# A change to a kernel

A Trainium2 kernel in Tile for eight cores. Each change is traced through the code before it is run; then its result is given, and at the end why.

## The reference

~~~python
import jax, jax.numpy as jnp
from jax import lax
import numpy as np
D_MODEL = 1024
BATCH = 1
SEQ = 1024
DEPTH = 1
N_META = 16
ROPE_THETA = 10000.0
EPS = 1e-6
BLOCK_Q = 128
MLA_HEADS = 8
MLA_Q_RANK = 256
MLA_KV_RANK = 128
MLA_NOPE_DIM = 64
MLA_ROPE_DIM = 32
MLA_QK_DIM = MLA_NOPE_DIM + MLA_ROPE_DIM
MLA_V_DIM = 64
DSA_HEADS = 8
DSA_HEAD_DIM = 64
IDX_HEADS = 8
IDX_DIM = 64
TOPK_MAX = 256
MIX_WIDTH = MLA_HEADS * MLA_V_DIM + DSA_HEADS * DSA_HEAD_DIM
IN_SIZES = (MLA_Q_RANK, MLA_KV_RANK, MLA_ROPE_DIM,
            DSA_HEADS * DSA_HEAD_DIM, DSA_HEADS * DSA_HEAD_DIM, DSA_HEADS * DSA_HEAD_DIM,
            IDX_HEADS * IDX_DIM, IDX_DIM, IDX_HEADS)
C_IN = sum(IN_SIZES)
D_FF_RAW = -(-8 * D_MODEL // 3)
D_FF = -(-D_FF_RAW // 256) * 256
kernel_name = 'hybrid_mla_dsa_meta_layer'
def rmsnorm(x, g):
    x32 = x.astype(jnp.float32)
    y = x32 * lax.rsqrt(jnp.mean(x32 * x32, axis=-1, keepdims=True) + EPS)
    return (y * g.astype(jnp.float32)).astype(x.dtype)
def rope(x, pos):
    half = x.shape[-1] // 2
    inv = jnp.power(ROPE_THETA, -jnp.arange(half, dtype=jnp.float32) / half)
    ang = pos.astype(jnp.float32)[:, None] * inv[None, :]
    cos = jnp.cos(ang)[:, None, :]
    sin = jnp.sin(ang)[:, None, :]
    x32 = x.astype(jnp.float32)
    x1, x2 = x32[..., :half], x32[..., half:]
    return jnp.concatenate([x1 * cos - x2 * sin, x2 * cos + x1 * sin], axis=-1).astype(x.dtype)
def to_blocks(a):
    b, tp = a.shape[0], a.shape[1]
    return a.reshape((b, tp // BLOCK_Q, BLOCK_Q) + a.shape[2:]).swapaxes(0, 1)
def from_blocks(a):
    a = a.swapaxes(0, 1)
    return a.reshape((a.shape[0], a.shape[1] * a.shape[2]) + a.shape[3:])
def causal_block_attention(q, k, v):
    tp = q.shape[1]
    scale = q.shape[-1] ** -0.5
    kpos = jnp.arange(tp)
    def one_block(args):
        qb, blk = args
        qpos = blk * BLOCK_Q + jnp.arange(BLOCK_Q)
        s = jnp.einsum('bqhd,bkhd->bhqk', qb, k, preferred_element_type=jnp.float32) * scale
        s = jnp.where((kpos[None, :] <= qpos[:, None])[None, None], s, -jnp.inf)
        p = jax.nn.softmax(s, axis=-1).astype(v.dtype)
        return jnp.einsum('bhqk,bkhd->bqhd', p, v)
    out = lax.map(one_block, (to_blocks(q), jnp.arange(tp // BLOCK_Q)))
    return from_blocks(out)
def indexed_sparse_attention(q, k, v, q_idx, k_idx, w_idx, topk):
    tp = q.shape[1]
    scale = q.shape[-1] ** -0.5
    idx_scale = IDX_DIM ** -0.5
    kpos = jnp.arange(tp)
    def one_block(args):
        qb, qib, wib, blk = args
        qpos = blk * BLOCK_Q + jnp.arange(BLOCK_Q)
        causal = kpos[None, :] <= qpos[:, None]
        logits = jnp.einsum('bqhd,bkd->bqhk', qib, k_idx, preferred_element_type=jnp.float32) * idx_scale
        score = jnp.einsum('bqh,bqhk->bqk', wib.astype(jnp.float32), jax.nn.relu(logits))
        score = jnp.where(causal[None], score, -jnp.inf)
        _, sel = lax.top_k(score, topk)
        valid = sel <= qpos[None, :, None]
        k_sel = jax.vmap(lambda kb, ib: kb[ib])(k, sel)
        v_sel = jax.vmap(lambda vb, ib: vb[ib])(v, sel)
        s = jnp.einsum('bqhd,bqkhd->bhqk', qb, k_sel, preferred_element_type=jnp.float32) * scale
        s = jnp.where(valid[:, None], s, -jnp.inf)
        p = jax.nn.softmax(s, axis=-1).astype(v.dtype)
        return jnp.einsum('bhqk,bqkhd->bqhd', p, v_sel)
    out = lax.map(one_block, (to_blocks(q), to_blocks(q_idx), to_blocks(w_idx), jnp.arange(tp // BLOCK_Q)))
    return from_blocks(out)
def hybrid_mixer(u, pos, topk, w_in, q_norm_g, w_uq, kv_norm_g, w_ukv, w_o):
    b, tp, _ = u.shape
    proj = u @ w_in
    splits = [int(v) for v in np.cumsum(IN_SIZES)[:-1]]
    c_q, c_kv, k_r, q_s, k_s, v_s, q_i, k_i, w_i = jnp.split(proj, splits, axis=-1)
    q = (rmsnorm(c_q, q_norm_g) @ w_uq).reshape(b, tp, MLA_HEADS, MLA_QK_DIM)
    q_mla = jnp.concatenate([q[..., :MLA_NOPE_DIM], rope(q[..., MLA_NOPE_DIM:], pos)], axis=-1)
    kv = (rmsnorm(c_kv, kv_norm_g) @ w_ukv).reshape(b, tp, MLA_HEADS, MLA_NOPE_DIM + MLA_V_DIM)
    k_rope = rope(k_r[:, :, None, :], pos)
    k_mla = jnp.concatenate([kv[..., :MLA_NOPE_DIM],
                             jnp.broadcast_to(k_rope, (b, tp, MLA_HEADS, MLA_ROPE_DIM))], axis=-1)
    v_mla = kv[..., MLA_NOPE_DIM:]
    o_mla = causal_block_attention(q_mla, k_mla, v_mla)
    q_s = rope(q_s.reshape(b, tp, DSA_HEADS, DSA_HEAD_DIM), pos)
    k_s = rope(k_s.reshape(b, tp, DSA_HEADS, DSA_HEAD_DIM), pos)
    v_s = v_s.reshape(b, tp, DSA_HEADS, DSA_HEAD_DIM)
    q_i = rope(q_i.reshape(b, tp, IDX_HEADS, IDX_DIM), pos)
    k_i = rope(k_i[:, :, None, :], pos)[:, :, 0, :]
    w_i = w_i * (IDX_HEADS ** -0.5)
    o_dsa = indexed_sparse_attention(q_s, k_s, v_s, q_i, k_i, w_i, topk)
    o = jnp.concatenate([o_mla.reshape(b, tp, MLA_HEADS * MLA_V_DIM),
                         o_dsa.reshape(b, tp, DSA_HEADS * DSA_HEAD_DIM)], axis=-1)
    return o @ w_o
def swiglu(u, w_gate, w_up, w_down):
    return (jax.nn.silu(u @ w_gate) * (u @ w_up)) @ w_down
def setup_float32(seed: int = 0) -> dict:
    key = jax.random.key(0)
    ks = jax.random.split(key, 16)
    f32 = jnp.float32
    def w(k, shape, fan_in):
        return jax.random.normal(k, shape, f32) * (fan_in ** -0.5)
    def g(k, shape):
        return 1.0 + 0.02 * jax.random.normal(k, shape, f32)
    return {
        'x': jax.random.normal(ks[0], (BATCH, SEQ, D_MODEL), f32),
        'meta_tokens': jax.random.normal(ks[1], (N_META, D_MODEL), f32),
        'attn_norm_g': g(ks[2], (DEPTH, D_MODEL)),
        'w_in': w(ks[3], (DEPTH, D_MODEL, C_IN), D_MODEL),
        'mla_q_norm_g': g(ks[4], (DEPTH, MLA_Q_RANK)),
        'w_uq': w(ks[5], (DEPTH, MLA_Q_RANK, MLA_HEADS * MLA_QK_DIM), MLA_Q_RANK),
        'mla_kv_norm_g': g(ks[6], (DEPTH, MLA_KV_RANK)),
        'w_ukv': w(ks[7], (DEPTH, MLA_KV_RANK, MLA_HEADS * (MLA_NOPE_DIM + MLA_V_DIM)), MLA_KV_RANK),
        'w_o': w(ks[8], (DEPTH, MIX_WIDTH, D_MODEL), MIX_WIDTH),
        'ffn_norm_g': g(ks[9], (DEPTH, D_MODEL)),
        'w_gate': w(ks[10], (DEPTH, D_MODEL, D_FF), D_MODEL),
        'w_up': w(ks[11], (DEPTH, D_MODEL, D_FF), D_MODEL),
        'w_down': w(ks[12], (DEPTH, D_FF, D_MODEL), D_FF),
        'final_norm_g': g(ks[13], (D_MODEL,)),
    }
def reference_float32(x, meta_tokens, attn_norm_g, w_in, mla_q_norm_g, w_uq, mla_kv_norm_g, w_ukv, w_o,
              ffn_norm_g, w_gate, w_up, w_down, final_norm_g):
    b, seq, _ = x.shape
    topk = min(TOPK_MAX, seq // 4)
    meta = jnp.broadcast_to(meta_tokens[None].astype(x.dtype), (b, N_META, D_MODEL))
    h = jnp.concatenate([meta, x], axis=1)
    t = h.shape[1]
    tp = -(-t // BLOCK_Q) * BLOCK_Q
    h = jnp.pad(h, ((0, 0), (0, tp - t), (0, 0)))
    pos = jnp.arange(tp, dtype=jnp.int32)
    for l in range(DEPTH):
        h = h + hybrid_mixer(rmsnorm(h, attn_norm_g[l]), pos, topk, w_in[l], mla_q_norm_g[l], w_uq[l],
                             mla_kv_norm_g[l], w_ukv[l], w_o[l])
        h = h + swiglu(rmsnorm(h, ffn_norm_g[l]), w_gate[l], w_up[l], w_down[l])
    h = rmsnorm(h, final_norm_g)
    return h[:, N_META:t]
_drawn_inputs = setup_float32
def setup_float32(seed=0):
    import zlib
    import numpy as np
    out = dict(_drawn_inputs(seed))
    spreads = {}
    factors = {'attn_norm_g': 5.028,
     'mla_q_norm_g': 8.0,
     'mla_kv_norm_g': 8.0,
     'ffn_norm_g': 3.887,
     'final_norm_g': 2.744}
    for name, (base, spread) in spreads.items():
        noise = np.random.default_rng([zlib.crc32(name.encode()), seed]).standard_normal(out[name].shape)
        drawn = base * np.exp(spread * noise) if base else spread * noise
        out[name] = __import__('jax').numpy.asarray(drawn.astype(out[name].dtype))
    for name, factor in factors.items():
        out[name] = (out[name] * factor).astype(out[name].dtype)
    return out
def setup_inputs():
    return {k: jnp.asarray(v).astype(jnp.bfloat16) for k, v in setup_float32(0).items()}
def reference(**inputs):
    out = reference_float32(**{k: v.astype(jnp.float32) for k, v in inputs.items()})
    return jax.tree.map(lambda v: v.astype(jnp.bfloat16), out)
~~~

## The kernel

This version passes the check below. Parts that the changes do not touch are left out, as marked.

~~~python
import ml_dtypes
import numpy as np
import concourse.bass as bass
from concourse import mybir
from concourse.libnrt import PhysicalAddress, get_dma_mask_from_physical, logical_to_physical_core_id
F32 = mybir.dt.float32
BF16 = mybir.dt.bfloat16
F16 = mybir.dt.float16
I32 = mybir.dt.int32
ALU = mybir.AluOpType
AF = mybir.ActivationFunctionType
AX = mybir.AxisListType
# ... lines 13 to 19 stand in the diff
    def cs(pos, half):
        inv = np.power(np.float32(10000.0), -np.arange(half, dtype=np.float32) / np.float32(half)).astype(np.float32)
        ang = (pos.astype(np.float32)[:, None] * inv[None, :]).astype(np.float32).astype(np.float64)
        return np.cos(ang), np.sin(ang)
    def rows(pos):
# ... lines 25 to 41 stand in the diff
    return main, meta
def kernel(tc, ins, outs):
    nc = tc.nc
    V, S, G, T, SY = nc.vector, nc.scalar, nc.gpsimd, nc.tensor, nc.sync
    x = ins["x"]
    w_in = ins["w_in"][0].rearrange("(k p) c -> p k c", p=128)
    tabs = _tables()
    t_main = nc.inline_tensor(tabs[0], name="tmain")
    t_meta = nc.inline_tensor(tabs[1], name="tmeta")
    t_eyeb = nc.inline_tensor(np.eye(128).astype(ml_dtypes.bfloat16), name="teyeb")
    t_eyeh = nc.inline_tensor(np.eye(128).astype(np.float16), name="teyeh")
    pid = SY.partition_id()
# ... lines 54 to 64 left out
    ):
        def f4(shape, dt=F32):
            return pf4.tile(shape, dt, name="f4", tag="f4")
        def f2(shape, dt=F32):
            return pf2.tile(shape, dt, name="f2", tag="f2")
        def b2(shape, dt=F16):
            return pb2.tile(shape, dt, name="b2", tag="b2")
        def W(shape):
            return pw.tile(shape, BF16, name="W", tag="W")
        def big(dt=F32, n=1024):
            return psb.tile([128, n], dt, name="big", tag="big")
        def sm(dt=F32, n=512):
            return pss.tile([128, n], dt, name="sm", tag="sm")
        def ac(dt=F32, n=512):
            return pss.tile([128, n], dt, name="ac", tag="ac")
        SYNC = mybir.DependencyInfo(mybir.DependencyClass.Sync, mybir.DependencyReason.DATA)
        def gate(dma, after):
# ... lines 82 to 88 stand in the diff
        g8 = cst.tile([8, 128], BF16, name="g8")
        w_ki = wt.tile([128, 8, 72], BF16, name="w_ki")
        w_qi = W([128, 8, 512])
        gkv = cst.tile([128, 128], BF16, name="gkv")
        gq = cst.tile([128, 256], BF16, name="gq")
        w_kvr = wt.tile([128, 8, 160], BF16, name="w_kvr")
        w_cqq = W([128, 3584])
        w_cq = w_cqq[:, 0:2048].rearrange("p (k c) -> p k c", k=8)
        w_uq = w_cqq[:, 2048:3584].rearrange("p (k c) -> p k c", k=2)
        w_ukv = wt.tile([128, 1024], BF16, name="w_ukv")
        SY.dma_start(out=xb[:], in_=x.rearrange("o (i c) d -> (o c) i d", c=8)[bass.ds(pid, 1), :, :].rearrange("o i d -> (o i) d"))
        SY.dma_start(out=w_ki[:], in_=w_in[:, :, 2464:2536])
        S.dma_start(out=eyeb[:], in_=t_eyeb[:, :])
        S.dma_start(out=g8[:], in_=ins["attn_norm_g"][0].rearrange("(k p) -> k p", p=128))
        S.dma_start(out=xmb[:], in_=ins["meta_tokens"][:, :])
# ... lines 104 to 106 left out
        S.activation(out=warm[:], in_=mhalf[:], func=AF.Square)
        SY.dma_start(out=tm[:], in_=t_main[bass.ds(pid, 1), :, :].rearrange("o i d -> (o i) d"))
        S.dma_start(out=eyeh[:], in_=t_eyeh[:, :])
        S.dma_start(out=tmm[:], in_=t_meta[:, :])
        for q in range(2):
            SY.dma_start(out=w_qi[:, :, 256 * q:256 * q + 256], in_=w_in[:, :, 1952 + 256 * q:2208 + 256 * q])
        SY.dma_start(out=w_kvr[:], in_=w_in[:, :, 256:416])
        S.dma_start(out=gkv[:], in_=ins["mla_kv_norm_g"][0:1, :].to_broadcast([128, 128]))
        S.dma_start(out=gq[:], in_=ins["mla_q_norm_g"][0:1, :].to_broadcast([128, 256]))
        SY.dma_start(out=w_cq, in_=w_in[:, :, 0:256])
        w_ks, w_vs, w_qs = W([128, 8, 512]), W([128, 8, 512]), W([128, 8, 512])
        gf = cst.tile([128, 1024], BF16, name="gf")
        gfin = cst.tile([128, 1024], BF16, name="gfin")
        junk = wk.tile([128, 1040], BF16, name="junk")
        junk2 = wk.tile([128, 1040], BF16, name="junk2")
# ... lines 122 to 124 left out
        st = cst.tile([128, 64], F32, name="st")
        stm = cst.tile([16, 16], F32, name="stm")
# ... lines 127 to 132 left out
        KIV = pw.tile([128, 2, 8, 256], F16, name="KIV", tag="W")
        KI, KV = KIV[:, 0], KIV[:, 1]
        KR = cst.tile([128, 8, 128], F16, name="KR")
        KS = pw.tile([128, 8, 512], F16, name="KS", tag="W")
        VS = W([128, 8, 512])
        w_o = [W([128, 4, 1024]) for _ in range(2)]
        kiM = cst.tile([128, 2, 16], F16, name="kiM")
        kvM = cst.tile([128, 256], F16, name="kvM")
        krM = cst.tile([128, 128], F16, name="krM")
        ksM = cst.tile([128, 4, 16], F16, name="ksM")
        vsM = cst.tile([128, 512], BF16, name="vsM")
        kiL = wk.tile([128, 256], F16, name="kiL")
        kvL = wk.tile([128, 256], F16, name="kvL")
        krL = wk.tile([128, 128], F16, name="krL")
        ksL = wk.tile([128, 512], F16, name="ksL")
        vsL = wk.tile([128, 512], BF16, name="vsL")
        qiT = wk.tile([128, 8, 128], F16, name="qiT", tag="qi2")
        cqT = wk.tile([128, 2, 128], F16, name="cqT")
        qT = wk.tile([128, 4, 8, 32], F16, name="qT")
        qaT = wk.tile([128, 4, 8, 32], F16, name="qaT")
        qsT = wk.tile([128, 4, 4, 2, 32], F16, name="qsT")
# ... lines 154 to 165 stand in the diff
            trig = cc.last_trigger
            cc.wait_inc(cc.sems[slot], 16, acquire=[dst])
            return trig
        SHUF = "R (b j) f -> S (R j) b f"
        G.memset(onesf[:], 1.0)
        dio = f4([128, 8, 8, 16], I32)
        G.iota(dio[:], pattern=[[128, 8], [1, 8], [8, 16]], base=0, channel_multiplier=-8)
        G.tensor_copy(sel[:], eyeb[:].rearrange("p (g q) -> p g q", g=4).unsqueeze(2).to_broadcast([128, 4, 4, 32]))
        pg = ac(BF16, 1024)
# ... lines 175 to 181 left out
        S.activation(out=junk[:, 0:1024], in_=xb[:], func=AF.Square, accum_out=st[:, 0:1])
# ... lines 183 to 190 left out
        def scaled_pe(r, n):
            V.tensor_scalar(out=diag[0:n, 0:n], in0=eyeh[0:n, 0:n], scalar1=r, scalar2=None, op0=ALU.mult)
            pr = ac()
            T.matmul(pr[:, 0:n], lhsT=onesf[0:n, :], rhs=diag[0:n, 0:n], start=True, stop=True)
            return pr
        def scaled(pr, src, n, lo):
            V.tensor_tensor(out=uf[:, :, lo:lo + n], in0=src, in1=pr[:, 0:n].unsqueeze(1).to_broadcast([128, 8, n]), op=ALU.mult)
        def proj(ps, w, lo, hi, both=False, meta=False, ks=range(8)):
            m = slice(128, 144) if meta else slice(0, 128)
            us = [uh, ul] if both else [uf]
            for k in ks:
                for j, u in enumerate(us):
                    T.matmul(ps, lhsT=u[:, k, m], rhs=w[:, k, lo:hi], start=(k == 0 and j == 0), stop=(k == 7 and j == len(us) - 1))
        def rope(out, src, nh, d, r, np_=128, tab=None, off=0, eng=None, add=None):
            tab = tm if tab is None else tab
            eng = eng or V
            h = d // 2
            o = off
            cos = tab[0:np_, o:o + d].unsqueeze(1).to_broadcast([np_, nh, d])
            ns = tab[0:np_, o + d:o + d + h].unsqueeze(1).to_broadcast([np_, nh, h])
            ps_ = tab[0:np_, o + d + h:o + 2 * d].unsqueeze(1).to_broadcast([np_, nh, h])
            A = f2([128, 512])
            B = f2([128, 512])
            Av = A[0:np_, 0:nh * d].rearrange("p (n d) -> p n d", n=nh)
            Bv = B[0:np_, 0:nh * d].rearrange("p (n d) -> p n d", n=nh)
            def mul(o_, i_, t_):
                if r is None:
                    eng.tensor_tensor(out=o_, in0=i_, in1=t_, op=ALU.mult)
                else:
                    eng.scalar_tensor_tensor(out=o_, in0=i_, scalar=r, in1=t_, op0=ALU.mult, op1=ALU.mult)
            mul(Av, src, cos)
            mul(Bv[:, :, 0:h], src[:, :, h:d], ns)
# ... lines 223 to 228 stand in the diff
            eng.tensor_copy(d[0:np_, 0:2, :], rb)
            eng.tensor_tensor(out=d[0:np_, 2:4, :], in0=rb, in1=d[0:np_, 0:2, :], op=ALU.subtract)
            return d
        def ki_T(d, np_, dst):
            p2 = sm(F16, 1024)
            dv = d[0:np_].rearrange("p a b -> p (a b)")
            for j in range(2):
                T.transpose(p2[:, j * np_:(j + 1) * np_], dv[:, j * 128:(j + 1) * 128], eyeh[0:np_, 0:np_])
            S.copy(out=dst, in_=p2[:, 0:2 * np_])
        def kv_a(ps, np_, meta, tab, so=2):
            ss = (stm if meta else st)
            S.activation(out=junk[0:np_, 0:128], in_=ps[0:np_, 0:128], func=AF.Square, accum_out=ss[0:np_, so:so + 1])
            kr = wk2.tile([128, 32], F32, name="krs")
            S.copy(out=kr[0:np_, :], in_=ps[0:np_, 128:160])
            r = wk2.tile([128, 32], F16, name="krr")
            rstd(ss[0:np_, so + 1:so + 2], ss[0:np_, so:so + 1], 128, np_)
            rope(r[0:np_, :].unsqueeze(1), kr[0:np_, :].unsqueeze(1), 1, 32, None, np_, tab, 128, eng=G)
            return r
        def kv_b(ps, np_, meta, dr, so=2):
            ss = (stm if meta else st)
            V.scalar_tensor_tensor(out=dr[0:np_, :], in0=ps[0:np_, 0:128], scalar=ss[0:np_, so + 1:so + 2], in1=gkv[0:np_, :], op0=ALU.mult, op1=ALU.mult)
        def kv_T(r, np_, dt, dr):
            p2 = sm(F16, 1024)
            T.transpose(p2[:, 0:np_], dr[0:np_, :], eyeh[0:np_, 0:np_])
            T.transpose(p2[64:96, 128:128 + np_], r[0:np_, :], eyeh[0:np_, 0:np_])
            S.copy(out=dt[:, 0:np_], in_=p2[:, 0:np_])
            S.copy(out=dt[64:96, 128:128 + np_], in_=p2[64:96, 128:128 + np_])
# ... lines 256 to 263 left out
        def qi_T(qd, hf):
            p2 = ac(F16, 1024)
            for h in range(4):
                T.transpose(p2[:, h * 128:(h + 1) * 128], qd[:, h, :], eyeh[:])
            S.copy(out=qiT[:, hf * 4:hf * 4 + 4, :].rearrange("p a b -> p (a b)"), in_=p2[:, 0:512])
        pmt = ac(BF16, 1024)
        for k in range(8):
            T.transpose(pmt[:, k * 16:(k + 1) * 16], xmb[:, k * 128:(k + 1) * 128], eyeb[0:16, 0:16])
        pki = sm()
# ... lines 273 to 278 stand in the diff
        ki_T(kd, 128, kiL[:])
        s_ki = send(0, KI, kiL[:])
        gate(SY.dma_start(out=w_uq, in_=ins["w_uq"][0].rearrange("(k p) c -> p k c", p=128)), s_ki)
        gate(SY.dma_start(out=w_ukv[:], in_=ins["w_ukv"][0]), s_ki)
        gate(SY.dma_start(out=w_ks[:], in_=w_in[:, :, 928:1440]), s_ki)
# ... lines 284 to 291 stand in the diff
        V.tensor_copy(uh[:, :, 128:144], tmt[:])
        V.tensor_tensor(out=ul[:, :, 128:144], in0=tmt[:], in1=uh[:, :, 128:144], op=ALU.subtract)
        G.memset(kvL[:], 0.0)
# ... lines 295 to 310 stand in the diff
        def KB(t, c0):
            return t[:, :, c0:c0 + 128].rearrange("p r (b j) -> p b r j", j=16)
        KIv = [KB(KI, 0), KB(KI, 128)]
        def idx_mm(h):
            pb = big()
            for half in range(2):
                for t in range(2):
                    T.matmul(pb[:, half * 512:(half + 1) * 512], lhsT=qiT[:, h, :], rhs=KIv[t][:, half * 4:half * 4 + 4], start=(t == 0), stop=(t == 1))
            return pb
        def idx_acc(h, pb):
            rl = f4([128, 1024])
            S.activation(out=rl[:], in_=pb[:], func=AF.Relu)
# ... lines 323 to 326 left out
        X = {}
# ... lines 328 to 332 left out
        def ff_load(n, after=None):
# ... lines 334 to 345 left out
        def c0():
            X["pc"] = ac()
            proj(X["pc"][:, 0:256], w_cq, 0, 256)
        def p0():
            S.activation(out=junk[:, 0:256], in_=X["pc"][:, 0:256], func=AF.Square, accum_out=st[:, 4:5])
            rstd(st[:, 5:6], st[:, 4:5], 256)
        def c1():
            X["pkv"] = sm()
            proj(X["pkv"][:, 0:160], w_kvr, 0, 160)
            qi_T(qd1, 1)
        def p1():
            X["krr"] = kv_a(X["pkv"], 128, False, tm)
# ... lines 358 to 431 stand in the diff
                cpo[h - 1]()
            idx_acc(h, pb)
            cpe[h]()
        Pb = []
        for par in range(2):
            row = []
            for g in range(4):
                n = 256 * (g + 1)
                t = wk.tile([128, n + 128], BF16, name=f"P{par}{g}")
                G.memset(t[:, n + 16:n + 128], 0.0)
# ... lines 442 to 475 left out
        def mla_oe(t):
            hg, g, p2 = t["hg"], t["g"], t["po"]
# ... lines 478 to 496 left out
        def dsa_od(t):
# ... lines 498 to 502 left out
            else:
                S.mul(out=ov, in_=iv, mul=t["su"])
        def dsa_oe(t):
            hg, g, p2 = t["hg"], t["g"], t["po"]
            for b in range(2):
                iv = p2[64 * b:64 * b + 64, 0:128].rearrange("p (a b q) -> p a b q", a=2, b=2)[:, :, b, :]
                (V.tensor_copy if t["last"] else S.copy)(out=oT[64 * b:64 * b + 64, 4 + 2 * hg:6 + 2 * hg, 32 * g:32 * g + 32], in_=iv)
        tiles = []
        for kind in range(2):
            for g in (3, 2, 1, 0):
                for hg in range(2):
                    n_ = len(tiles)
# ... lines 515 to 526 stand in the diff
                tiles[8 * kind + hg]["m9"] = m9[:, hg, :]
                tiles[8 * kind + hg]["n9"] = n2[:, hg:hg + 1]
        def s_S(t):
            t["ps"] = ac() if t["last"] else big()
            (dsa_s if t["kind"] else mla_s)(t["ps"], t["hg"], t["g"])
            if t["g"] < 3:
                (dsa_m if t["kind"] else mla_m)(t["ps"][:, t["n"]:t["n"] + 16], t["hg"], t["g"])
        def s_max(t):
            n = t["n"]
            if t["g"] < 3:
                V.tensor_reduce(out=t["nm"], in_=t["ps"][:, 0:n + 16], axis=AX.X, op=ALU.max, negate=True)
# ... lines 538 to 547 left out
        def s_sum(t):
            if t["g"] == 3:
                V.tensor_tensor(out=t["su"], in0=t["su"], in1=t["su2"], op=ALU.add)
            V.reciprocal(t["su"], t["su"])
        def s_T(t):
            nb = t["nb"]
            split = [nb] if nb <= 5 else [(nb + 1) // 2, nb // 2]
            t["pp"] = []
            i0 = 0
            for ns in split:
                pp = sm(BF16, 1024)
                for i in range(ns):
                    b = i0 + i
                    T.transpose(pp[:, i * 128:(i + 1) * 128], t["P"][:, b * 128:b * 128 + 128], eyeb[:])
                t["pp"].append((pp, i0, ns))
                i0 += ns
        def s_Te(t, k, eng):
            if k == 0:
                t["pT"] = wk2.tile([128, 9, 128], BF16, name="pT")
            if k < len(t["pp"]):
                pp, i0, ns = t["pp"][k]
                (S.copy if eng is S else V.tensor_copy)(out=t["pT"][:, i0:i0 + ns, :].rearrange("p a b -> p (a b)"), in_=pp[:, 0:ns * 128])
        def s_PV(t):
            (dsa_pv if t["kind"] else mla_pv)(t)
        def s_od(t):
            (dsa_od if t["kind"] else mla_od)(t)
        def s_O(t):
            t["po"] = sm(BF16, 1024)
# ... lines 576 to 618 stand in the diff
            V.scalar_tensor_tensor(out=o8[:], in0=o8[:], scalar=1.0, in1=v8[:], op0=ALU.mult, op1=ALU.mult, accum_out=tv[:, 6:7])
            V.tensor_scalar(out=tv[:, 6:7], in0=tv[:, 6:7], scalar1=-1.0e29, scalar2=None, op0=ALU.max)
            V.tensor_scalar(out=dmask[:], in0=score[:], scalar1=tv[:, 6:7], scalar2=NEG, op0=ALU.is_lt, op1=ALU.mult)
        def meta_cols(w):
            ps = sm()
            for k in range(8):
                for q in range(4):
                    T.matmul(ps[32 * q:32 * q + 32, 0:128], lhsT=uf[:, k, 128:160], rhs=w[:, k, 128 * q:128 * q + 128], start=(k == 0), stop=(k == 7), tile_position=(0, 32 * q))
            return ps
        def ks_proj():
            pks = ac()
            proj(pks[:], w_ks, 0, 512)
            ksr = f2([128, 512])
            S.copy(out=ksr[:], in_=pks[:])
            X["ksq"] = b2([128, 8, 64])
            rope(X["ksq"][:], ksr[:].rearrange("p (n d) -> p n d", n=8), 8, 64, None, eng=G)
        def vs_proj():
            pvs = ac()
            proj(pvs[:], w_vs, 0, 512)
            S.copy(out=vsL[:], in_=pvs[:])
            X["s_vs"] = send(4, VS[:], vsL[:], SHUF, sizes={"b": 8})
# ... lines 640 to 691 left out
        def acc_sq(half, so):
# ... lines 693 to 695 left out
            else:
                V.scalar_tensor_tensor(out=st[:, so:so + 1], in0=st[:, so + 1:so + 2], scalar=1.0 / 1024, in1=st[:, so:so + 1], op0=ALU.mult, op1=ALU.add)
                G.tensor_tensor(out=st[:, so:so + 1], in0=st[:, so:so + 1], in1=mhalf[:], op=ALU.pow)
        def half_proj(fin, w):
            ps = []
            def a():
                ps.append(ac())
                proj(ps[0][:], w, 0, 512, ks=range(4))
            def b():
                proj(ps[0][:], w, 0, 512, ks=range(4, 8))
                fin(ps[0])
            return a, b
        qs_a, qs_b = half_proj(qs_fin, w_qs)
# ... lines 709 to 745 stand in the diff
                s_exp(tiles[i + 1])
            if i:
                s_O(tiles[i - 1])
                s_oe(tiles[i - 1])
            s_PV(t)
# ... lines 751 to 756 stand in the diff
        out_proj(1, [4, 5])
        s_O(tiles[15])
        s_oe(tiles[15])
        cc_cm.__exit__(None, None, None)
        def rows_T(half):
            p2 = sm(BF16, 1024)
            for k in range(4):
                T.transpose(p2[:, k * 128:(k + 1) * 128], hg[:, half * 512 + k * 128:half * 512 + (k + 1) * 128], eyeb[:])
            (V.tensor_copy if half else S.copy)(out=hgT[:, 4 * half:4 * half + 4, :].rearrange("p a b -> p (a b)"), in_=p2[:, 0:512])
# ... lines 766 to 769 left out
        S.activation(out=warm[:], in_=tiles[15]["su"], func=AF.Silu)
# ... lines 771 to 774 left out
        V.tensor_scalar(out=diag[:], in0=eyeh[:], scalar1=st[:, 20:21], scalar2=None, op0=ALU.mult)
# ... lines 776 to 787 left out
        def ff_act(i):
            b0, nb = groups_ff[i]
            pg, pu = pgu.pop(i)
# ... lines 791 to 808 left out
        S.copy(out=Rb[:], in_=pr[:, 0:128])
# ... lines 810 to 827 left out
        S.mul(out=yo[:, 0:512], in_=y[:], mul=st[:, 24:25])
        V.scalar_tensor_tensor(out=yo[:, 512:1024], in0=acc[1][:, 0:512], scalar=st[:, 24:25], in1=gfin[:, 512:1024], op0=ALU.mult, op1=ALU.mult)
        o_v = outs[0][0].rearrange("(i r) d -> i r d", r=8)
        SY.dma_start(out=o_v[:, 0, :], in_=yo[:])
        ms.__exit__(None, None, None)
        with tc.collective(replica_groups=groups, shared_outs=[e[:] for e in every], sems=3) as c2:
            for arm in tc.SwitchCoreId([ET.Pool], n=128):
# ... lines 835 to 838 left out
                if rank == 0:
                    c2.wait_entry_barrier(synchronizes=[])
                for i, (c0, c1) in enumerate(pieces):
                    if rank:
                        c2.remote_dma(every[i][:, rank - 1, :], yo[:, c0:c1], remote_sem=c2.sems[i], pid=to.pnc, routing_id=to.rid, dma_engine_mask=masks[rank])
                    else:
                        c2.wait_inc(c2.sems[i], sum(m.bit_count() for m in masks[1:]), acquire=[every[i][:]])
            for i, (c0, c1) in enumerate(pieces):
                SY.dma_start(out=o_v[:, 1:8, c0:c1], in_=every[i][:])
~~~

## The check

Each version is built for the chip and then run in the instruction-level simulator with its race detector on. The run must end, and the outputs must be finite and agree with the reference within bounds. A version can fail by a data race, a semaphore race, a deadlock, NaN or inf, wrong values, a read of memory that it has not written, or a refusal by the build. The simulator fills memory that was never written with NaN and refuses most reads of bytes that still belong to an earlier tile. Tile gives a tile its slot at its first write; tiles of one tag take their slots in the order in which the code first writes them, while other ready work may be reordered; a deadlock over slots is found when the kernel is built. The race detector takes semaphore waits and drains, with what follows from them, as order. Queue order serves between TensorE's matmuls and transposes, except in the row-tile case below; on another engine it does not order a compute instruction's write after an earlier compute instruction's read, whatever the distance. It also counts as data races, when nothing orders them, two engines on one PSUM bank and 32-partition quadrant, reads included; two matmuls from different row tiles of one tiling mode into one bank and quadrant; and two Pool instructions in which different Q7 cores both read or both write the same 16 partitions, the cores being counted from each operand's start partition. A wait on an engine's compute instruction covers its earlier compute instructions. Most reads of SBUF or PSUM bytes last written under another tensor's name are refused, padding included.

## Change 1, to the kernel above

~~~diff
--- before.py
+++ after.py
@@ -13,7 +13,7 @@
 NEG = -1.0e30
 EPS = 1e-6
 NCORE = 8
-NROUND = 7
+NROUND = 11
 def input_shard_spec():
     return {}
 def _tables():
@@ -25,17 +25,11 @@
         c, s = cs(pos, 32)
         c16, s16 = cs(pos, 16)
         return np.concatenate([c, c, -s, s, c16, c16, -s16, s16], axis=1)
-    main = np.zeros((NCORE, 128, 320), np.float32)
+    main = np.zeros((NCORE, 128, 256), np.float32)
     for c in range(NCORE):
         main[c, :, :192] = rows(16 + 8 * np.arange(128) + c)
         main[c, :, 192] = c
-        main[c, :, 240:248] = np.arange(1, 9)
-        sz = [2.0 / 3.0 ** (n + 1) for n in range(NROUND)]
-        main[c, :, 256:258] = (1 + sz[0], -(1 + 2 * sz[0]))
-        for n in range(NROUND):
-            main[c, :, 258 + 2 * n:260 + 2 * n] = (sz[n], -sz[n])
-            d = (0.0, sz[n]) if n == NROUND - 1 else (sz[n + 1] - sz[n], 2 * (sz[n] - sz[n + 1]))
-            main[c, :, 288 + 2 * n:290 + 2 * n] = d
+        main[c, :, 240:248] = np.arange(1, 9) - 0.5
     meta = np.zeros((128, 256), np.float32)
     for q in range(4):
         meta[32 * q:32 * q + 16, :192] = rows(np.arange(16))
@@ -82,7 +76,7 @@
             tc.add_manual_dep(dma.ins, after.ins.name, SYNC, reason="queue order")
         xb = cst.tile([128, 1024], BF16, name="xb")
         xmb = f2([16, 1024], BF16)
-        tm = cst.tile([128, 320], F32, name="tm")
+        tm = cst.tile([128, 256], F32, name="tm")
         tmm = cst.tile([128, 256], F32, name="tmm")
         eyeb = cst.tile([128, 128], BF16, name="eyeb")
         eyeh = cst.tile([128, 128], F16, name="eyeh")
@@ -154,12 +148,13 @@
         wukT = wk.tile([64, 8, 128], BF16, name="wukT", tag="wk2")
         score = wk.tile([128, 1040], F32, name="score")
         mask = cst.tile([128, 1024], BF16, name="mask")
+        mask2 = cst.tile([128, 1024], BF16, name="mask2")
         sel = cst.tile([128, 4, 4, 32], BF16, name="sel")
         groups = [list(range(8))]
         cc_cm = tc.collective(replica_groups=groups, shared_outs=[KIV[:], KR[:], KS[:], VS[:]], sems=5)
         cc = cc_cm.__enter__()
         ET = mybir.EngineType
-        ms = tc.manual_schedule(engines={ET.PE, ET.DVE, ET.Activation})
+        ms = tc.manual_schedule(engines={ET.PE, ET.DVE, ET.Activation, ET.Pool})
         ms.__enter__()
         def send(slot, dst, src, pat="R p f -> S p R f", **kw):
             cc.remote_dma_broadcast_einops(dst, src, remote_sem=cc.sems[slot], repeat=pat, **kw)
@@ -223,6 +218,7 @@
             mul(Bv[:, :, h:d], src[:, :, 0:h], ps_)
             (add or eng).tensor_tensor(out=out, in0=Av, in1=Bv, op=ALU.add)
         G.tensor_scalar(out=mask[:], in0=dio[:].rearrange("p a b c -> p (a b c)"), scalar1=tm[:, 192:193], scalar2=NEG, op0=ALU.is_gt, op1=ALU.mult)
+        G.tensor_scalar(out=mask2[:], in0=mask[:], scalar1=2.0, scalar2=None, op0=ALU.add)
         def split_hl(r, np_, eng):
             d = wk2.tile([128, 4, 64], F16, name="kid")
             rb = r[0:np_, :].unsqueeze(1).to_broadcast([np_, 2, 64])
@@ -273,6 +269,8 @@
         proj(pki[:, 0:72], w_ki, 0, 72, both=True)
         pq0 = ac()
         proj(pq0[:, 0:256], w_qi, 0, 256, both=True, ks=range(4))
+        junkm = f2([16, 1024], BF16)
+        S.activation(out=junkm[:], in_=xmb[:], func=AF.Square, accum_out=stm[:, 0:1])
         kir = wk2.tile([128, 64], F32, name="kir")
         rope(kir[:].unsqueeze(1), pki[:, 0:64].unsqueeze(1), 1, 64, st[:, 1:2])
         kd = split_hl(kir, 128, V)
@@ -284,8 +282,6 @@
         gate(SY.dma_start(out=w_vs[:], in_=w_in[:, :, 1440:1952]), s_ki)
         proj(pq0[:, 0:256], w_qi, 0, 256, both=True, ks=range(4, 8))
         V.tensor_scalar(out=st[:, 8:16], in0=pki[:, 64:72], scalar1=(8 ** -0.5) * 0.125, scalar2=st[:, 1:2], op0=ALU.mult, op1=ALU.mult)
-        junkm = f2([16, 1024], BF16)
-        S.activation(out=junkm[:], in_=xmb[:], func=AF.Square, accum_out=stm[:, 0:1])
         rstd(stm[:, 1:2], stm[:, 0:1], 1024, 16)
         tmt = f2([128, 8, 16])
         V.tensor_tensor(out=tmt[:], in0=pmt[:, 0:128].rearrange("p (k c) -> p k c", k=8), in1=gT[:].unsqueeze(2).to_broadcast([128, 8, 16]), op=ALU.mult)
@@ -295,16 +291,14 @@
         G.memset(uf[:, :, 144:160], 0.0)
         G.memset(kvM[:], 0.0)
         G.memset(krM[:], 0.0)
+        pq1 = sm()
+        proj(pq1[:, 0:256], w_qi, 256, 512, both=True, ks=range(4))
         pr = scaled_pe(st[:, 1:2], 128)
+        proj(pq1[:, 0:256], w_qi, 256, 512, both=True, ks=range(4, 8))
         qr0, qd0 = qi_rows(pq0)
         qi_lo(qr0, qd0)
-        pq1 = sm()
-        proj(pq1[:, 0:256], w_qi, 256, 512, both=True, ks=range(4))
         qi_T(qd0, 0)
-        proj(pq1[:, 0:256], w_qi, 256, 512, both=True, ks=range(4, 8))
         scaled(pr, tt[:], 128, 0)
-        prm = scaled_pe(stm[:, 1:2], 16)
-        scaled(prm, tmt[:], 16, 128)
         qr1, qd1 = qi_rows(pq1)
         qi_lo(qr1, qd1)
         G.memset(qT[96:128], 0.0)
@@ -358,74 +352,77 @@
             X["cqn"] = wk.tile([128, 256], F16, name="cqn")
             V.scalar_tensor_tensor(out=X["cqn"][:], in0=X["pc"][:, 0:256], scalar=st[:, 5:6], in1=gq[:], op0=ALU.mult, op1=ALU.mult)
         def c2():
+            prm = scaled_pe(stm[:, 1:2], 16)
+            scaled(prm, tmt[:], 16, 128)
+            X["pki"] = ac()
+            proj(X["pki"][0:16, 0:72], w_ki, 0, 72, both=True, meta=True)
+        def p2():
+            kv_b(X["pkv"], 128, False, krL)
+            X["kis"] = wk2.tile([128, 64], F32, name="kir")
+            S.mul(out=X["kis"][0:16, :], in_=X["pki"][0:16, 0:64], mul=stm[:, 1:2])
+            kr = wk2.tile([128, 64], F32, name="kirr")
+            rope(kr[0:16, :].unsqueeze(1), X["kis"][0:16, :].unsqueeze(1), 1, 64, None, 16, tmm, eng=G)
+            X["kdm"] = split_hl(kr, 16, G)
+        def c3():
             X["pcq"] = sm(F16, 1024)
             for k in range(2):
                 T.transpose(X["pcq"][:, k * 128:(k + 1) * 128], X["cqn"][:, k * 128:(k + 1) * 128], eyeh[:])
             X["puk"] = ac(BF16, 1024)
             for h in range(8):
                 T.transpose(X["puk"][:, h * 128:(h + 1) * 128], w_ukv[:, h * 128:(h + 1) * 128], eyeb[:])
-        def p2():
-            kv_b(X["pkv"], 128, False, krL)
+        def p3():
             S.copy(out=cqT[:].rearrange("p a b -> p (a b)"), in_=X["pcq"][:, 0:256])
             S.copy(out=wukT[:].rearrange("p a b -> p (a b)"), in_=X["puk"][0:64, :])
-        def c3():
+        def c4():
+            kv_T(X["krr"], 128, kvL, krL)
+            send(1, KV, kvL[:])
+            s_kr = send(2, KR[:], krL[:], SHUF, sizes={"b": 8})
+            gate(SY.dma_start(out=w_qs[:], in_=w_in[:, :, 416:928]), s_kr)
+            for i in range(2):
+                gate(SY.dma_start(out=w_o[i][:], in_=ins["w_o"][0].rearrange("(k p) c -> p k c", p=128)[:, 4 * i:4 * i + 4, :]), s_kr)
+            X["pkm"] = sm()
+            proj(X["pkm"][0:16, 0:160], w_kvr, 0, 160, meta=True)
+        def p4():
+            X["krm"] = kv_a(X["pkm"], 16, True, tmm)
+        def c5():
             X["pu"] = []
             for mk, h0, h1 in ((sm, 0, 5), (ac, 5, 8)):
                 ps = mk()
                 X["pu"].append(ps)
                 for k in range(2):
                     T.matmul(ps[:, 0:96 * (h1 - h0)], lhsT=cqT[:, k, :], rhs=w_uq[:, k, 96 * h0:96 * h1], start=(k == 0), stop=(k == 1))
-            kv_T(X["krr"], 128, kvL, krL)
-            send(1, KV, kvL[:])
-            s_kr = send(2, KR[:], krL[:], SHUF, sizes={"b": 8})
-            gate(SY.dma_start(out=w_qs[:], in_=w_in[:, :, 416:928]), s_kr)
-            for i in range(2):
-                gate(SY.dma_start(out=w_o[i][:], in_=ins["w_o"][0].rearrange("(k p) c -> p k c", p=128)[:, 4 * i:4 * i + 4, :]), s_kr)
-        def p3():
-            X["qm"] = wk.tile([128, 8, 96], F16, name="qm")
-            for ps, h0, h1 in ((X["pu"][0], 0, 5), (X["pu"][1], 5, 8)):
-                v = ps[:, 0:96 * (h1 - h0)].rearrange("p (n d) -> p n d", n=h1 - h0)
-                rope(X["qm"][:, h0:h1, 64:96], v[:, :, 64:96], h1 - h0, 32, None, 128, tm, 128)
-                S.copy(out=X["qm"][:, h0:h1, 0:64], in_=v[:, :, 0:64])
-        def c4():
-            X["pki"] = ac()
-            proj(X["pki"][0:16, 0:72], w_ki, 0, 72, both=True, meta=True)
-        def p4():
-            X["kis"] = wk2.tile([128, 64], F32, name="kir")
-            S.mul(out=X["kis"][0:16, :], in_=X["pki"][0:16, 0:64], mul=stm[:, 1:2])
-            kr = wk2.tile([128, 64], F32, name="kirr")
-            rope(kr[0:16, :].unsqueeze(1), X["kis"][0:16, :].unsqueeze(1), 1, 64, None, 16, tmm, eng=G)
-            X["kdm"] = split_hl(kr, 16, G)
-        def c5():
+        def p5():
+            qms = [wk.tile([128, h1 - h0, 96], F16, name=f"qm{h0}") for h0, h1 in ((0, 5), (5, 8))]
+            X["qm"] = [qms[0][:, h] for h in range(5)] + [qms[1][:, h] for h in range(3)]
+            vs = [ps[:, 0:96 * n].rearrange("p (n d) -> p n d", n=n) for ps, n in zip(X["pu"], (5, 3))]
+            for qm, v in zip(qms, vs):
+                S.copy(out=qm[:, :, 0:64], in_=v[:, :, 0:64])
+            for qm, v, n in zip(qms, vs, (5, 3)):
+                rope(qm[:, :, 64:96], v[:, :, 64:96], n, 32, None, 128, tm, 128)
+            kv_b(X["pkm"], 16, True, krM)
+        def c6():
+            ki_T(X["kdm"], 16, kiM[:].rearrange("p a b -> p (a b)"))
+            kv_T(X["krm"], 16, kvM, krM)
+        def c7():
             pq = ac(F16, 1024)
             for h in range(8):
-                T.transpose(pq[0:96, h * 128:(h + 1) * 128], X["qm"][:, h, :], eyeh[:])
+                T.transpose(pq[0:96, h * 128:(h + 1) * 128], X["qm"][h], eyeh[:])
+            pm = ac()
+            for h in range(8):
+                for t in range(2):
+                    T.matmul(pm[:, h * 16:(h + 1) * 16], lhsT=qiT[:, h, :], rhs=kiM[:, t, :], start=(t == 0), stop=(t == 1))
             S.mul(out=qT[0:96], in_=pq[0:96, :].rearrange("p (h g q) -> p g h q", h=8, g=4), mul=96 ** -0.5)
-            X["pkm"] = sm()
-            proj(X["pkm"][0:16, 0:160], w_kvr, 0, 160, meta=True)
-        def p5():
-            X["krm"] = kv_a(X["pkm"], 16, True, tmm)
-        def c6():
+            rm = wk.tile([128, 8, 16], F32, name="rm")
+            S.activation(out=rm[:].rearrange("p a b -> p (a b)"), in_=pm[:, 0:128], func=AF.Relu)
+            V.tensor_tensor(out=rm[:], in0=rm[:], in1=st[:, 8:16].unsqueeze(2).to_broadcast([128, 8, 16]), op=ALU.mult)
+            V.tensor_reduce(out=score[:, 1024:1040], in_=rm[:].rearrange("p a b -> p b a"), axis=AX.X, op=ALU.add)
             for mk, h0 in ((ac, 0), (sm, 4)):
                 pa = mk()
                 for h in range(4):
                     T.matmul(pa[:, h * 128:(h + 1) * 128], lhsT=wukT[:, h0 + h, :], rhs=qT[0:64, :, h0 + h, :], start=True, stop=True)
                 S.copy(out=qaT[:, :, h0:h0 + 4, :], in_=pa[:].rearrange("p (h g q) -> p g h q", h=4, g=4))
-        def p6():
-            kv_b(X["pkm"], 16, True, krM)
-        def c7():
-            ki_T(X["kdm"], 16, kiM[:].rearrange("p a b -> p (a b)"))
-            pm = ac()
-            for h in range(8):
-                for t in range(2):
-                    T.matmul(pm[:, h * 16:(h + 1) * 16], lhsT=qiT[:, h, :], rhs=kiM[:, t, :], start=(t == 0), stop=(t == 1))
-            rm = wk.tile([128, 8, 16], F32, name="rm")
-            S.activation(out=rm[:].rearrange("p a b -> p (a b)"), in_=pm[:, 0:128], func=AF.Relu)
-            V.tensor_tensor(out=rm[:], in0=rm[:], in1=st[:, 8:16].unsqueeze(2).to_broadcast([128, 8, 16]), op=ALU.mult)
-            V.tensor_reduce(out=score[:, 1024:1040], in_=rm[:].rearrange("p a b -> p b a"), axis=AX.X, op=ALU.add)
-            kv_T(X["krm"], 16, kvM, krM)
         cpe = [c0, c1, c2, c3, c4, c5, c6, c7]
-        cpo = [p0, p1, p2, p3, p4, p5, p6]
+        cpo = [p0, p1, p2, p3, p4, p5, lambda: None]
         for h in range(8):
             pb = idx_mm(h)
             if h:
@@ -515,12 +512,14 @@
                     tiles.append(dict(kind=kind, hg=hg, g=g, n=256 * (g + 1), nb=2 * g + 3, P=Pb[hg][g], last=n_ >= 14,
                                       nm=sm_t[:, 4 * n_:4 * n_ + 1], nm2=sm_t[:, 4 * n_ + 1:4 * n_ + 2],
                                       su=sm_t[:, 4 * n_ + 2:4 * n_ + 3], su2=sm_t[:, 4 * n_ + 3:4 * n_ + 4]))
-        def meta3(kind):
+        def meta3_pe(kind):
             p9 = ac()
-            m9 = wk2.tile([128, 2, 16], F32, name="m9")
+            m9 = X["m9"] = wk2.tile([128, 2, 16], F32, name="m9")
             for hg in range(2):
                 (dsa_m if kind else mla_m)(p9[:, 16 * hg:16 * hg + 16], hg, 3)
             S.copy(out=m9[:].rearrange("p a b -> p (a b)"), in_=p9[:, 0:32])
+        def meta3_v(kind):
+            m9 = X["m9"]
             n2 = wk2.tile([128, 2], F32, name="n9")
             V.tensor_reduce(out=n2[:], in_=m9[:], axis=AX.X, op=ALU.max, negate=True)
             for hg in range(2):
@@ -576,43 +575,38 @@
             T.transpose(t["po"][:, 0:128], t["od"][:], eyeb[:])
         def s_oe(t):
             (dsa_oe if t["kind"] else mla_oe)(t)
-        A = st[:, 16:17]
-        stp = cst.tile([128, 64], F32, name="stp")
-        cur = cst.tile([128, 2 * NROUND + 2], F32, name="cur")
-        nxt = cst.tile([128, 2 * NROUND], F32, name="nxt")
+        A, rA, top, thr = (st[:, c:c + 1] for c in (16, 18, 19, 28))
+        s16 = wk.tile([128, 1040], F16, name="s16")
+        tb = cst.tile([128, 2 * NROUND + 2], F32, name="tb")
         tv = cst.tile([128, 8], F32, name="tv")
-        cn = cst.tile([128, 2 * NROUND], F32, name="cn")
+        cn = cst.tile([128, NROUND], F32, name="cn")
         def topk_begin():
             V.tensor_reduce(out=A, in_=score[:], axis=AX.X, op=ALU.max, apply_absolute_value=True)
-            V.tensor_scalar(out=A, in0=A, scalar1=1.0001, scalar2=1e-20, op0=ALU.mult, op1=ALU.add)
-            V.tensor_scalar(out=st[:, 17:18], in0=A, scalar1=2.0, scalar2=None, op0=ALU.mult)
-            V.tensor_scalar(out=score[:, 1024:1040], in0=score[:, 1024:1040], scalar1=st[:, 17:18], scalar2=None, op0=ALU.add)
-            V.tensor_scalar(out=cur[:, 0:2], in0=tm[:, 256:258], scalar1=A, scalar2=None, op0=ALU.mult)
-            V.scalar_tensor_tensor(out=score[:, 0:1024], in0=score[:, 0:1024], scalar=st[:, 17:18], in1=mask[:], op0=ALU.add, op1=ALU.add)
-            V.tensor_scalar(out=stp[:], in0=tm[:, 256:320], scalar1=A, scalar2=None, op0=ALU.mult)
+            V.tensor_scalar(out=A, in0=A, scalar1=1.001, scalar2=1e-20, op0=ALU.mult, op1=ALU.add)
+            V.memset(tb[:, 0:1], 0.0)
+            V.reciprocal(rA, A)
+            V.tensor_scalar(out=score[:, 1024:1040], in0=score[:, 1024:1040], scalar1=rA, scalar2=2.0, op0=ALU.mult, op1=ALU.add)
+            V.scalar_tensor_tensor(out=score[:, 0:1024], in0=score[:, 0:1024], scalar=rA, in1=mask2[:], op0=ALU.mult, op1=ALU.add)
+            V.tensor_scalar(out=s16[:], in0=score[:], scalar1=-2.0, scalar2=-4.0, op0=ALU.add, op1=ALU.max)
         def topk_count(n):
-            S.activation(out=junk2[:], in_=score[:], func=AF.Sign, bias=cur[:, 2 * n + 1:2 * n + 2], accum_out=cn[:, 2 * n + 1:2 * n + 2])
-            V.tensor_scalar(out=junk[:], in0=score[:], scalar1=cur[:, 2 * n:2 * n + 1], scalar2=None, op0=ALU.is_ge, op1=ALU.add, accum_out=cn[:, 2 * n:2 * n + 1])
+            V.tensor_scalar(out=junk[:], in0=s16[:], scalar1=tb[:, n:n + 1], scalar2=None, op0=ALU.is_ge, op1=ALU.add, accum_out=cn[:, n:n + 1])
         def topk_a(n):
-            c1 = cn[:, 2 * n:2 * n + 1]
-            V.tensor_tensor(out=nxt[:, 2 * n:2 * n + 2], in0=cur[:, 2 * n:2 * n + 2], in1=stp[:, 32 + 2 * n:34 + 2 * n], op=ALU.add)
-            V.tensor_scalar(out=c1, in0=c1, scalar1=255.5, scalar2=None, op0=ALU.is_ge)
+            V.tensor_scalar(out=cn[:, n:n + 1], in0=cn[:, n:n + 1], scalar1=255.5, scalar2=2.0 ** -n, op0=ALU.is_ge, op1=ALU.mult)
         def topk_b(n):
-            c1, c2 = cn[:, 2 * n:2 * n + 1], cn[:, 2 * n + 1:2 * n + 2]
-            V.tensor_scalar(out=c2, in0=c2, scalar1=511.0 - 1040.0, scalar2=c1, op0=ALU.is_ge, op1=ALU.add)
-        def topk_c(n):
-            c2 = cn[:, 2 * n + 1:2 * n + 2]
-            V.scalar_tensor_tensor(out=cur[:, 2 * n + 2:2 * n + 4], in0=stp[:, 2 + 2 * n:4 + 2 * n], scalar=c2, in1=nxt[:, 2 * n:2 * n + 2], op0=ALU.mult, op1=ALU.add)
-        top, ntop = cur[:, 2 * NROUND:2 * NROUND + 1], cur[:, 2 * NROUND + 1:2 * NROUND + 2]
+            if n < NROUND - 1:
+                V.tensor_scalar(out=tb[:, n + 1:n + 2], in0=cn[:, n:n + 1], scalar1=tb[:, n:n + 1], scalar2=-(2.0 ** -(n + 1)), op0=ALU.add, op1=ALU.add)
+            else:
+                V.tensor_scalar(out=top, in0=cn[:, n:n + 1], scalar1=tb[:, n:n + 1], scalar2=2.0, op0=ALU.add, op1=ALU.add)
         def topk_finish_a():
-            S.activation(out=junk2[:], in_=score[:], func=AF.Sign, bias=ntop, accum_out=tv[:, 4:5])
+            V.tensor_scalar(out=thr, in0=top, scalar1=-1.0, scalar2=None, op0=ALU.mult)
             X["cand"] = pf4.tile([128, 1040], F32, name="f4", tag="f4")
             V.scalar_tensor_tensor(out=X["cand"][:], in0=score[:], scalar=top, in1=score[:], op0=ALU.is_lt, op1=ALU.mult)
+            S.activation(out=junk2[:], in_=score[:], func=AF.Sign, bias=thr, accum_out=tv[:, 4:5])
         def topk_finish_b():
             v8 = cst.tile([128, 8], F32, name="v8")
             V.max(out=v8[:], in_=X["cand"][:])
             V.tensor_scalar(out=tv[:, 5:6], in0=tv[:, 4:5], scalar1=-0.5, scalar2=256.0 - 520.0, op0=ALU.mult, op1=ALU.add)
-            V.tensor_scalar(out=tv[:, 5:6], in0=tv[:, 5:6], scalar1=8.0, scalar2=0.5, op0=ALU.min, op1=ALU.add)
+            V.tensor_scalar(out=tv[:, 5:6], in0=tv[:, 5:6], scalar1=8.0, scalar2=1.0, op0=ALU.min, op1=ALU.max)
             o8 = cst.tile([128, 8], F32, name="o8")
             V.tensor_scalar(out=o8[:], in0=tm[:, 240:248], scalar1=tv[:, 5:6], scalar2=None, op0=ALU.is_le)
             V.scalar_tensor_tensor(out=o8[:, 0:7], in0=o8[:, 1:8], scalar=-1.0, in1=o8[:, 0:7], op0=ALU.mult, op1=ALU.add)
@@ -709,37 +703,43 @@
         fill = {0: [qs_a], 1: [qs_b, ks_T], 2: [ks_meta], 3: [vs_meta], 4: [qs_T], 9: [mla_up],
                 12: [lambda: add_x(0), lambda: out_proj(0, [0])], 13: [lambda: out_proj(0, [1, 2, 3])],
                 14: [lambda: add_x(1), lambda: out_proj(1, [0, 1])], 15: [lambda: out_proj(1, [2, 3])]}
+        def rnd(n):
+            topk_count(n)
+            topk_a(n)
+        topk_begin()
         s_S(tiles[0])
-        meta3(0)
-        topk_begin()
-        topk_count(0)
+        meta3_pe(0)
+        s_S(tiles[1])
+        ks_proj()
+        rnd(0)
+        meta3_v(0)
+        topk_b(0)
         s_max(tiles[0])
-        s_S(tiles[1])
         s_exp(tiles[0])
-        topk_a(0)
-        topk_b(0)
-        ks_proj()
-        topk_c(0)
+        rnd(1)
+        vs_proj()
         s_max(tiles[1])
-        vs_proj()
+        topk_b(1)
         for i, t in enumerate(tiles):
-            rnd = i + 1 if i < 6 else None
-            if rnd:
-                topk_count(rnd)
-                topk_a(rnd)
-            elif i == 6:
+            ns = [2 * i + 2, 2 * i + 3] if i < 4 else [10] if i == 4 else []
+            ve = V if i >= 4 else S
+            s_T(t)
+            if ns:
+                rnd(ns[0])
+            if i == 5:
+                topk_finish_b()
+            s_Te(t, 0, ve)
+            s_Te(t, 1, V if i >= 8 else S)
+            s_sum(t)
+            if ns:
+                topk_b(ns[0])
+            if i == 4:
                 topk_finish_a()
-            s_T(t)
-            s_Te(t, 0, V)
-            s_Te(t, 1, V if i >= 8 else S)
-            if rnd:
-                topk_b(rnd)
-            s_sum(t)
-            if rnd:
-                topk_c(rnd)
-            elif i == 6:
-                topk_finish_b()
-                meta3(1)
+            if i == 6:
+                meta3_pe(1)
+                meta3_v(1)
+            if len(ns) > 1:
+                rnd(ns[1])
             if i + 2 < 16:
                 s_S(tiles[i + 2])
             if i + 1 < 16:
@@ -751,6 +751,8 @@
             s_od(t)
             if i + 2 < 16:
                 s_max(tiles[i + 2])
+            if len(ns) > 1:
+                topk_b(ns[1])
             for f in fill.get(i, []):
                 f()
         out_proj(0, [4, 5])
~~~

### Trace

1. Hunks in the diff's order.
- `NROUND` 7 to 11.
- `main` 320 to 256 columns; columns 240:248 become j-0.5; step tables removed.
- `tm` 320 to 256 columns.
- New `mask2` (cst, BF16, 2048 B per partition); Pool joins `manual_schedule`.
- `mask2` is written by Pool from `mask`.
- `junkm` and its Square move up (f2 tag, `stm[:,0:1]`).
- `pq1` (sm) projections move before `qi_rows(pq0)`; `prm` and its `scaled` move into c2.
- c2..c7 and p2..p5 are reordered; `qm` becomes two tiles; p6 is a no-op.
- `meta3` is split in two, with `X["m9"]` between.
- Top-k becomes 11 binary rounds on `s16` (F16), with `tb`, `cn`, and `st` columns 16, 18, 19, 28.
- The main loop is re-sequenced with two rounds per tile.

2. Is every `tm` column still written? Readers shown use 0:192 (rope), 192, 240:248. The removed reads of 256:320 were in `topk_begin`, which is rewritten. `t_main` rows are 256 wide and so is `tm`. Closed by `tm = cst.tile([128, 256]...)`.

3. `mask2 = mask + 2.0`: `mask` holds 0 or -1e30, so `mask2` holds 2 or -1e30 in BF16, both finite. Pool writes `mask` one line before over the same 128 partitions from partition 0, so each Q7 core reads its own part, and Tile tracks the dependency. Operands are in SBUF, legal for Pool.

4. Does fixing Pool's order make a cycle? Pool now executes in code order: `send(0)` with `cc.wait_inc`, memsets, ropes, `send(1)`, `send(2)`, and so on. Each Pool instruction depends on earlier code. A wait needs the other cores' sends, which they reach by the same order without needing anything later. All cores run one program, so each core sends slot 0 before it needs slot 1. Each of the SY queue's gated DMAs waits on an earlier trigger, which does not wait on that DMA. No cycle in the printed lines.

5. `tmt` now lives until c2. It is an f2 tile; what is written under f2 meanwhile? Shown: the Pool rope in p1 (`A`, `B`); the two `qi_rows` are left out. Slots come from a free pool, not a fixed ring, so one pinned tile costs one slot. Before the change `tmt` was already live across `qi_rows(pq0)`. The second `qi_rows` has the same peak as the first, and `kv_a` needs `A`, `B` only. The peak is not raised. `junkm` is written while `xmb` lives; it is a dead Square output and frees at once, so the following rope can at most be delayed.

6. PSUM slots, taking two sm and two ac as the tighter case (pool lines left out).
- `pq1` is the third sm after `pki` and `ki_T`'s p2; `pki`'s last read is the `st[:, 8:16]` line, earlier. `pr` (ac) follows pmt and pq0; pmt's last read is `tmt`, earlier. `qi_T(qd0,0)` comes after `qi_rows(pq0)`.
- c0 `pc` (ac), c1 `pkv` (sm) and qi_T p2 (ac). At h=2, p1 reads `pc` to the end, then c2 takes `prm` and `X["pki"]` in ac: `pc` and qi_T's p2 are free. 
- h=3: p2 ends `pkv` and `X["pki"]`; c3 takes `pcq`, `puk`. h=4: p3 ends both; c4 takes kv_T p2 and `pkm` in sm. h=5: c5 takes `pu[0]` in sm beside `pkm`, and `pu[1]` in ac. h=6: p5 ends `pu` and `pkm`; c6 takes two sm. h=7: pq, pm in ac, then `pa` in ac after `S.mul` of pq, one in sm.
Nothing waits on a later release.

7. Data order in the stages. c4's meta projection reads `uf[:, k, 128:144]`, written by `scaled(prm, ...)` in c2. c2's own projection uses `uh`, `ul`, written earlier. `X["cqn"]` from p1 is transposed in c3, copied in p3 and used in c5. `krL` is written by `kv_b` in p2 and transposed in c4. `krM` is written in p5, after p4's `krm`, and used in c6. `kiM` is written in c6 and read in c7. `X["kdm"]` from p2 feeds c6. `qm` columns 0:64 come from ScalarE and 64:96 from VectorE, both before c7's `X["qm"][h]`, which is a valid [128, 96] view. `qT[0:96]` is written before the `pa` matmuls in the same c7. `score[:, 1024:1040]` is written in c7, before `topk_begin`.

8. `w_qs` and `w_o` DMAs are now issued before c5 reads `w_uq`, which shares `w_cqq`. Could a W slot cycle follow? If `w_o` waits for `w_cqq`, that frees at c5's matmuls, which need `cqT` and `w_uq`; the `w_uq` DMA is gated on `s_ki` and is earlier. So the wait resolves. First-write order within tag W is unchanged in the shown lines.

9. Binary search by hand. `tb[0]=0`. After n: tb+ind·2^-n-2^-(n+1), so n=0 gives +0.5 or -0.5; n=5 moves by ±2^-6; n=9 writes `tb[10]`, an odd multiple of 2^-10. At n=10 top = tb + ind·2^-10 + 2, the least grid point whose F16 count is below 256. `tb` has 24 columns and `cn` 11, so indices fit. Thresholds are exact in F16.

10. Does F16 rounding break the final FP32 selection? Rounding is monotone and thresholds representable, so score ≥ top implies s16 ≥ t: the FP32 count never exceeds the F16 count, hence stays below 256. The candidates lie in about 2^-10 plus a half unit, close to the old 2/3^7 = 0.00091 width. Eight slots of `V.max` served that width before.

11. Early rows with fewer than 256 valid keys: every round gives 0, so t ends at -1+2^-10 = -0.99902. Scores are at least -1/1.001 = -0.99900, above it by about 2e-5, so all valid keys lie above top. Candidates are then 0 or -1e30; the count is clamped to 1..8; with at least 17 valid keys `v8` is all 0, and threshold 0 keeps every valid score (near 1 to 3) and drops -1e30. Masked `s16` is clamped to -4 before F16, so no inf.

12. Pick index: k = -sum/2 - 264 = 256 - count, from 1 to 8. `j-0.5 <= k` selects j up to k, the same rule as the old +0.5 on k. A tie of a score with top counts one half and admits an extra key or so; only rows whose grid point lands on an exact score, such as 0, meet it. That is a small change among 256 keys.

13. Is the round order complete? rnd(0), b(0), rnd(1), b(1) before the loop; i=0: 2, 3; i=3: 8, 9; i=4: 10, then `topk_finish_a`. Each b(n) precedes rnd(n+1). `topk_finish_b` at i=5 writes `dmask` before i=6 issues `s_S(tiles[8])`. `meta3_pe(1)` and `meta3_v(1)` also precede it; `meta3_v(0)` precedes `s_max(tiles[0])`.

14. Big slots: `s_S(tiles[i+2])` comes after `s_exp(tiles[i])` in every trip (tile 0's before the loop). `cand` (f4) spans i=4 to i=5, and shown code there writes no other f4 tile. `st` columns 18, 19, 28: the shown other columns are 0 to 5, 8 to 16, 20, 24; uses in left-out lines cannot be checked.

15. Legality: pointer scalars are FP32 [128,1]; the Trainium skill's VectorE page allows them beside a 16-bit stream. `accum_out` is FP32. Same-bank PSUM reads keep Tile's serialization, and VectorE's ropes read at most one PSUM operand. SBUF grows by roughly 3.5 KiB (`mask2` 2048, `s16` 2080, less the tables); the total cannot be formed.

16. No fault is established. The riskiest new access is `tmt` read in c2 after a longer life, closed by the free-pool peak in step 5; next is the selection on rounded scores, closed by monotone rounding in step 10. The remaining risk is the unseen space total and slot counts. The forecast is a pass.

Verdict before the run: it passes the check (chance of passing: 77 in 100).

### Result

The version passed the check.

## Why change 1 passed

A near version produced NaN or inf:

~~~text
concourse.bass_interp.WorkerFailure: Worker process crashed during simulation: 1 (exit code 1), 2 (exit code 1), 3 (exit code 1), 4 (exit code 1), 5 (exit code 1), 6 (exit code 1), 7 (exit code 1), 8 (exit code 1)
Worker 1 raised bass_rust.NonfiniteError: s16_637 has 65920 nonfinite elements, 49.519230769230774%
(The other workers' errors are in this exception's `raised`, and on stderr.)
~~~

From that version to this one (the hunks that bear on the fault; 3 others are left out):

~~~diff
--- before.py
+++ after.py
@@ -218,4 +219,5 @@
             (add or eng).tensor_tensor(out=out, in0=Av, in1=Bv, op=ALU.add)
         G.tensor_scalar(out=mask[:], in0=dio[:].rearrange("p a b c -> p (a b c)"), scalar1=tm[:, 192:193], scalar2=NEG, op0=ALU.is_gt, op1=ALU.mult)
+        G.tensor_scalar(out=mask2[:], in0=mask[:], scalar1=2.0, scalar2=None, op0=ALU.add)
         def split_hl(r, np_, eng):
             d = wk2.tile([128, 4, 64], F16, name="kid")
@@ -583,10 +585,8 @@
             V.tensor_scalar(out=A, in0=A, scalar1=1.001, scalar2=1e-20, op0=ALU.mult, op1=ALU.add)
             V.memset(tb[:, 0:1], 0.0)
-            V.tensor_scalar(out=A2, in0=A, scalar1=2.0, scalar2=None, op0=ALU.mult)
             V.reciprocal(rA, A)
-            V.tensor_scalar(out=score[:, 1024:1040], in0=score[:, 1024:1040], scalar1=A2, scalar2=None, op0=ALU.add)
-            V.scalar_tensor_tensor(out=score[:, 0:1024], in0=score[:, 0:1024], scalar=A2, in1=mask[:], op0=ALU.add, op1=ALU.add)
-            V.tensor_scalar(out=s16[:], in0=score[:], scalar1=rA, scalar2=-2.0, op0=ALU.mult, op1=ALU.add)
-            V.tensor_scalar(out=s16[:], in0=s16[:], scalar1=-4.0, scalar2=None, op0=ALU.max)
+            V.tensor_scalar(out=score[:, 1024:1040], in0=score[:, 1024:1040], scalar1=rA, scalar2=2.0, op0=ALU.mult, op1=ALU.add)
+            V.scalar_tensor_tensor(out=score[:, 0:1024], in0=score[:, 0:1024], scalar=rA, in1=mask2[:], op0=ALU.mult, op1=ALU.add)
+            V.tensor_scalar(out=s16[:], in0=score[:], scalar1=-2.0, scalar2=-4.0, op0=ALU.add, op1=ALU.max)
         def topk_count(n):
             V.tensor_scalar(out=junk[:], in0=s16[:], scalar1=tb[:, n:n + 1], scalar2=None, op0=ALU.is_ge, op1=ALU.add, accum_out=cn[:, n:n + 1])
~~~

The easiest place to break was the narrow copy of the scores. Masked scores sit near -1e30, since `mask2` is `mask` (0 or `NEG`) plus 2.0, and `s16` is F16, which cannot hold -1e30. The passing line `V.tensor_scalar(out=s16[:], in0=score[:], scalar1=-2.0, scalar2=-4.0, op0=ALU.add, op1=ALU.max)` shifts and clamps within one instruction. The Trainium skill's VectorE page gives FP32 internal compute, so the value is at least -4 before it is written as F16.

The near version wrote `s16` with `scalar1=rA, scalar2=-2.0, op0=ALU.mult, op1=ALU.add` and applied `ALU.max` with -4.0 only in a second instruction. The first write already overflowed, and the simulator stopped with `s16_637 has 65920 nonfinite elements`.

The count fits the causal mask. A core c has 8j+c+1 valid keys among the 1024 masked columns in row j (the 16 meta columns carry no mask), 65024+128(c+1) in all, so 131072 less that is masked; for c = 0 this is 65920, and 65920 of 128·1040 is the printed 49.519 per cent. The rule that decides is the simulator's refusal of non-finite values, taken from the message; the overflow follows from the code's dtype. `mask2` carries the +2 shift, so normalising needs no separate pass.

On a chip. No chip run of this version is shown, and a pass in the simulator leaves that open.

The trace in hindsight. Step 11 decided it: "Masked `s16` is clamped to -4 before F16, so no inf", though step 16 ranked other accesses as riskier.

One step is loose enough to count as false. Step 4, "Pool now executes in code order: send(0) with cc.wait_inc", treats the wait as a Pool instruction; by default it executes nothing and holds no engine, and later accesses of `acquire=[dst]` wait. Its conclusion stands.

Steps 5, 6 and 14 rested on left-out lines: `qi_rows`, the pool sizes and other `st` columns. Step 10's eight candidate slots were taken from the old width, not proved. The pass settles the space and slot doubts for the build, and the value doubts for this input in the simulator only.

To carry over. When masked scores with a huge negative fill are copied to a narrower float that cannot hold the fill, such as F16, check that the clamp is applied before the narrowing write or in the same instruction, not in a later one on the narrow tile.
